# A change to a kernel

A Trainium2 kernel in Tile. Each change is traced through the code before it is run; then its result is given, and at the end why.

## The inputs

From the reference program:

~~~python
D_MODEL = 1024
BATCH = 1
SEQ = 256
DEPTH = 1
GRID_W = 64
CTX_LEN = 256
EPS = 1e-6
POS_BASE = 10000.0
N_MOD = 6
GLA_HEADS = 4
GLA_DK = 64
GLA_DV = 128
GLA_RANK = 16
GLA_GATE_NORM = 16.0
GLA_CHUNK = 64
GLA_QK_W = GLA_HEADS * GLA_DK
GLA_V_W = GLA_HEADS * GLA_DV
HY_WIDTH = D_MODEL - GLA_V_W
HY_ORDER = 2
HY_BANDS = 16
HY_EMB = 2 * HY_BANDS + 1
HY_HIDDEN = 64
HY_SHORT = 3
HY_MIN_DECAY = math.log(1e-2) / 1.5
HY_MAX_DECAY = math.log(1e-2) / 0.3
HY_FILTER_SCALE = 0.02
PROJ_SPLITS = (GLA_QK_W, 2 * GLA_QK_W, 2 * GLA_QK_W + GLA_V_W, 2 * GLA_QK_W + 2 * GLA_V_W,
               2 * GLA_QK_W + 2 * GLA_V_W + GLA_RANK, 2 * GLA_QK_W + 2 * GLA_V_W + 2 * GLA_RANK)
D_IN = 2 * GLA_QK_W + 2 * GLA_V_W + 2 * GLA_RANK + (HY_ORDER + 1) * HY_WIDTH
N_EXPERTS = 16
EC_FACTOR = 2
D_EXPERT = 1024
DEPTH_2 = 2
HEAD_DIM = 64
H_A = D_MODEL // HEAD_DIM
KV_A = 4
G_A = H_A // KV_A
WINDOW_A = 128
BLOCK_A = 128
H_B = D_MODEL // HEAD_DIM
BLOCK_B = 64
RMS_EPS = 1e-6
def setup_inputs(seed=0):
    out = dict(first_inputs(seed))
    for name, value in second_inputs(seed + 1).items():
        if name != "x":
            out[name + "_2"] = value
    return out
def setup_inputs(seed=0):
    import zlib
    import numpy as np
    out = dict(_drawn_inputs(seed))
    spreads = {}
    factors = {'ctx': 3.085,
     'c_ctx': 4.282,
     'norm_mix_g': 4.944,
     'gla_ba_f': 6.787,
     'gla_ba_b': 7.648,
     'gla_norm_g': 8.0,
     'hy_conv_b': 3.664,
     'hy_freq': 8.0,
     'norm_ffn_g': 8.0,
     'norm_mix_2': 3.883,
     'norm_ffn_2': 3.092,
     'norm_final_2': 19.099,
     'sink_a_2': 64.0}
    for name, (base, spread) in spreads.items():
        noise = np.random.default_rng([zlib.crc32(name.encode()), seed]).standard_normal(out[name].shape)
        drawn = base * np.exp(spread * noise) if base else spread * noise
        out[name] = jnp.asarray(drawn.astype(out[name].dtype))
    for name, factor in factors.items():
        out[name] = (out[name] * factor).astype(out[name].dtype)
    return out
~~~

## The kernel

This version passes the check below. Parts that the changes do not touch are left out, as marked.

~~~python
import math
from contextlib import ExitStack
import numpy as np
import concourse.bass as bass
import concourse.tile as tile
from concourse import mybir
F32 = mybir.dt.float32
F32R = mybir.dt.float32r
U32 = mybir.dt.uint32
AF = mybir.ActivationFunctionType
ALU = mybir.AluOpType
AX = mybir.AxisListType
PSUM = bass.MemoryType.PSUM
T = 256
D = 1024
# ... lines 16 to 22 left out
    return np.ascontiguousarray(np.asarray(a), dtype=np.float32)
# ... lines 24 to 57 left out
def _tables():
    f = np.float32
    t = {}
    rows = T // 64
    r = np.repeat(np.arange(rows, dtype=f), 64)
    col = np.tile(np.arange(64, dtype=f), rows)
# ... lines 64 to 75 stand in the diff
    z = np.concatenate([tl, np.cos(fb * w), -np.sin(fb * w)], axis=-1)
    t["z"] = z.T
    deltas = np.abs(np.linspace(math.log(1e-2) / 1.5, math.log(1e-2) / 0.3, 512, dtype=f))
    t["decay"] = np.exp(-tl * deltas).reshape(2, 128, 512).transpose(1, 0, 2).reshape(128, -1)
# ... lines 80 to 82 left out
    bf = (same & (s <= u)) * 1.0
    bb = (same & (s >= u)) * 1.0
# ... lines 85 to 90 left out
    gt = ((s2 > u2) * 1.0).reshape(2, 128, 256).transpose(1, 0, 2).reshape(128, -1)
    lt = ((s2 < u2) * 1.0).reshape(2, 128, 256).transpose(1, 0, 2).reshape(128, -1)
    t["gla"] = np.concatenate([bf - ref_f, bf, bb - ref_b, bb, gf, gb, gt, lt], axis=1) / 16
    ident = np.eye(128)
    rsum = np.zeros((128, 32))
    for q in range(4):
# ... lines 97 to 103 stand in the diff
    da = np.where(dist <= 128, dist, far)
    d1 = np.where(dist <= 64, dist, far)
    d2 = np.where((dist % 4 == 0) & (dist <= 256), dist, far)
    d3 = np.where((dist % 16 == 0) & (dist <= 1024), dist, far)
    A, B = [], []
    for tt in range(2):
        rr = slice(tt * 128, tt * 128 + 128)
        A.append(da[rr])
        B.append(np.concatenate([d1[rr], d2[rr, rr], d3[rr, rr]], axis=1))
    t["dist"] = np.concatenate(A + B, axis=1)
    return {k: np.ascontiguousarray(v, dtype=f) for k, v in t.items()}
def layout(i):
# ... lines 116 to 118 left out
    at = 0
# ... lines 120 to 143 left out
    a["wout"] = _f(_chunks(_tiles(i["w_out"][0])))
# ... lines 145 to 159 left out
    gu, dn = [], []
    for l in range(2):
        g, u = i["w_gate_2"][l], i["w_up_2"][l]
        gu.append(_chunks(_tiles(np.stack([g.reshape(1024, NF, 128), u.reshape(1024, NF, 128)], axis=2).reshape(1024, -1))))
        dn.append(_chunks(_tiles(i["w_down_2"][l])))
    a["gu"] = _f(np.concatenate(gu))
    a["dn"] = _f(np.concatenate(dn))
    return a
def unlayout(o):
# ... lines 169 to 174 stand in the diff
        self.sent = []
    def ahead(self, upto):
        while len(self.sent) < min(upto, len(self.chunks)):
            src = self.chunks[len(self.sent)]
            t = self.alloc("w")
            self.nc.sync.dma_start(t[:, : src.shape[1]], src)
            self.sent.append(t)
    def get(self, n):
        self.ahead(n + self.look)
        return self.sent[n]
def build(tc, I, out, debug=None):
    with ExitStack() as es:
        _build(es, tc, tc.nc, I, out, debug or {})
def _build(es, tc, nc, I, out, debug):
    cp = es.enter_context(tc.tile_pool(name="cp", bufs=1))
# ... lines 190 to 195 left out
    V, S, G, P = nc.vector, nc.scalar, nc.gpsimd, nc.tensor
    def ps():
        return pp.tile([128, 512], F32, tag="ps", name="ps")
    def big(name, dt=F32, shape=(128, 2048)):
        return bp.tile(list(shape), dt, tag="big", name=name)
    def mid(name, dt=F32, shape=(128, 1024)):
        return sp.tile(list(shape), dt, tag="mid", name=name)
    def hlf(name, dt=F32, shape=(128, 512)):
        return kp.tile(list(shape), dt, tag="half", name=name)
    def sml(name, dt=F32, shape=(128, 256)):
        return tp.tile(list(shape), dt, tag="sml", name=name)
    def few(name, n):
        return mp.tile([128, n], F32, tag="few%d" % n, name=name)
    def r(ap):
        return ap.bitcast(F32)
# ... lines 211 to 213 left out
    order = []
    where = {}
    def add(name, arr, lo, hi):
# ... lines 217 to 225 stand in the diff
    add("qkva", I["qkva"], 0, 6)
    add("outa", I["outa"], 0, 4)
    add("gu0", I["gu"], 0, NF)
    add("dn0", I["dn"], 0, 11)
    for j in range(8):
        add("qkb%d" % j, I["qkb"], 3 * j, 3 * j + 3)
# ... lines 232 to 234 left out
    add("dn1", I["dn"], 11, 22)
    st = Stream(nc, big, order, 4)
    def load(t, name, src=None):
        nc.sync.dma_start(t, I[name] if src is None else src)
        return t
# ... lines 240 to 270 stand in the diff
    V.memset(eps, EPS)
    modx = cp.tile([128, 48], F32, name="modx")
    modc = cp.tile([128, 16], F32, name="modc")
    def rsqrt(dst, src, scale):
        S.activation(dst, src, AF.Ln, bias=eps, scale=scale)
        S.activation(dst, dst, AF.Exp, scale=-0.5)
        return dst
    def total(ssum):
        p = ps()
        P.matmul(p[:, :T], ones, ssum, start=True, stop=True)
        return p[:, :T]
# ... lines 282 to 296 stand in the diff
        P.matmul(o, a[1], b[0], start=False, stop=stop)
    def tilew(parts, i):
        hi, lo = parts[i // 8]
        j = (i % 8) * 128
        return hi[:, j:j + 128], lo[:, j:j + 128]
    def hk(hs, k, a=0, b=T):
        return hs[k // 4][:, k % 4, 0, a:b], hs[k // 4][:, k % 4, 1, a:b]
    def hs_tiles(name, n=8):
        return [big("%s%d" % (name, i), F32R, (128, 4, 2, T)) for i in range(-(-n // 4))]
    sc = cp.tile([128, 8, 32], F32, name="sc")
# ... lines 307 to 335 stand in the diff
        rs = rsqrt(sml("rs"), total(ss), 1.0 / D)
# ... lines 337 to 344 stand in the diff
        hs = hs_tiles(name)
        for k in range(0, 8, 2):
            h = hlf("h", F32, (128, 2, T))
            for q in range(2):
                E.tensor_scalar(h[:, q], xn[:, T * (k + q):T * (k + q) + T], ge[:, k + q:k + q + 1],
                                mod[:, k + q:k + q + 1], ALU.mult, ALU.add)
# ... lines 351 to 427 stand in the diff
        for k in range(8):
            hi, lo = w[k // 4]
# ... lines 430 to 449 stand in the diff
                    hi, lo = w[kk // 2]
# ... lines 451 to 459 stand in the diff
        p = ps()
        for d in range(2):
            sts = range(tt, 2) if d == 0 else range(0, tt + 1)
            for q in sts:
                P.matmul(p[:, 256 * d:256 * d + 256], gl(d, q, tt), la["c"][:, q, 256 * d:256 * d + 256],
                         start=(q == sts[0]), stop=(q == sts[-1]))
# ... lines 466 to 472 stand in the diff
            hi, lo = w[k // 4]
# ... lines 474 to 489 stand in the diff
        for m in range(2):
            P.transpose(p[:, 128 * m:128 * m + 128], kT[:, m, 128 * tt:128 * tt + 128], ident)
        ktd = sml("ktd")
# ... lines 493 to 506 left out
        for v, src in ((2, kT), (0, qT)):
# ... lines 508 to 534 left out
        for tt in range(2):
# ... lines 536 to 554 left out
    def scores(d):
        mk = maskf if d == 0 else maskb
        for hp in range(2):
            p = ps()
            rr = slice(64 * hp, 64 * hp + 64)
            for tt in range(2):
                for h2 in range(2):
                    o = 256 * tt + 128 * h2
                    cc = slice(128 * tt, 128 * tt + 128)
                    P.matmul(p[:, o:o + 128], E[d][rr, h2, 2, cc], E[d][rr, h2, 0, cc], start=True, stop=True)
# ... lines 565 to 573 stand in the diff
        state_step(m // 2)
    G.tensor_add(scm[0], scm[0], scm[1])
    state_step(2)
    to_tc(0)
# ... lines 578 to 584 stand in the diff
                hi, lo = w[kk // 2]
# ... lines 586 to 592 stand in the diff
        for h in range(4):
            P.matmul(po[tt][:, 128 * h:128 * h + 128], scm[0][:, tt, h, :], vx[:, tt, 128 * h:128 * h + 128],
# ... lines 595 to 600 left out
                             sst[:, n if d == 0 else 3 - n, d, h // 2, :], start=False, stop=(h == 3 and d == 1))
        for h in range(4):
# ... lines 603 to 608 stand in the diff
            V.scalar_tensor_tensor(gs[:, tt, cs], po[tt][:, cs], r8[:, 4 * tt + h:4 * tt + h + 1], gs[:, tt, cs],
                                   ALU.mult, ALU.mult)
    yT = [big("yT%d" % i, F32R, (128, 4, 2, T)) for i in range(2)]
    for h in range(4):
        p = ps()
        for tt in range(2):
# ... lines 615 to 617 left out
    def spectrum(src, o, half):
        cs = slice(256 * half, 256 * half + 256)
        pu = [ps(), ps()]
        for z in range(2):
            for ft in range(2):
                for tt in range(2):
                    P.matmul(pu[z][:, 256 * ft:256 * ft + 256], dft[:, z, tt, 128 * ft:128 * ft + 128],
                             src[:, tt, cs], start=(tt == 0), stop=(tt == 1))
        kr, ks = spec[o][:, 0, :, cs], spec[o][:, 1, :, cs]
        ur, us = (q.rearrange("p (a b) -> p a b", a=2) for q in pu)
        y = mid("Y", F32, (128, 2, 2, 256))
        for z, (a, b, op) in enumerate(((kr, ks, ALU.subtract), (ks, kr, ALU.add))):
            t = hlf("Yt", F32, (128, 2, 256))
            V.tensor_mul(y[:, z], ur, a)
            V.tensor_mul(t, us, b)
# ... lines 633 to 645 stand in the diff
    for half in range(2):
        p = ps()
# ... lines 648 to 709 stand in the diff
    V.reciprocal(den, den)
    for tt in range(2):
        V.tensor_scalar(aff[:, tt, :], aff[:, tt, :], den[:, tt:tt + 1], None, ALU.mult)
    p = ps()
    for tt in range(2):
# ... lines 715 to 720 stand in the diff
        V.match_replace(wk, m8, wk, -1.0)
    V.tensor_scalar(wk, wk, 0.0, None, ALU.is_lt)
    p = ps()
    for tt in range(2):
        P.transpose(p[:, 16 * tt:16 * tt + 16], wk[:, 128 * tt:128 * tt + 128], ident[:16, :16])
    mt = cp.tile([128, 2, 16], F32, name="mt")
    V.tensor_copy(mt.rearrange("p a b -> p (a b)"), p[:, :32])
    p = ps()
    for tt in range(2):
        for q in range(tt + 1):
# ... lines 731 to 749 stand in the diff
        for tt in range(2):
# ... lines 751 to 757 stand in the diff
            self.g, self.pre = g, pre
            self.hs = hs_tiles("hs")
            self.acc = {}
        def add(self, name, sq):
            if name in self.acc:
                a = sml("ssq")
                G.tensor_add(a, self.acc[name], sq)
                sq = a
            self.acc[name] = sq
        def put(self, k, xk):
            hi, lo = hk(self.hs, k)
# ... lines 769 to 777 left out
        def finish(self, cols):
            shapes = [("row", sml("rs"), T)] + ([("col", few("rc", 2), 2)] if cols else [])
            self.r1 = {}
            for kind, dst, n in shapes:
# ... lines 782 to 791 left out
                if self.pre is not None:
# ... lines 793 to 799 left out
                    dst = dst2
# ... lines 801 to 809 left out
    for e in range(NEXP):
        pwT = sml("pwT")
        p = ps()
        for tt in range(2):
# ... lines 814 to 818 left out
        gu = ps()
# ... lines 820 to 836 left out
        for n in range(4):
            w = st.get(where["down%d" % e] + n)
            for kk in range(2):
                k = 2 * n + kk
                q = k % 4
                for dh in range(2):
                    P.matmul(y2[dh][32 * q:32 * q + 32, :], hT[:, k % 2, 32 * (k // 2):32 * (k // 2) + 32],
                             w[:, 1024 * kk + 512 * dh:1024 * kk + 512 * dh + 512], start=(k < 4), stop=(k >= 4))
        ye = mid("ye", F32, (128, 2, 512))
        S.copy(ye[:, 0], y2[0])
# ... lines 847 to 852 stand in the diff
            P.matmul(p[:, :T], ye[:, m // 4, 128 * (m % 4):128 * (m % 4) + 128], pwT, start=True, stop=True)
            V.scalar_tensor_tensor(acc[:, m, :], p[:, :T], modx[:, 40 + m:41 + m], acc[:, m, :], ALU.mult, ALU.add)
            if feed is not None:
                feed.put(m, acc[:, m, :])
    dump("x2", acc)
    dist = big("dist", F32, (128, 512 + 1024))
    load(dist, "dist")
    feed.finish(True)
    for k in range(8):
        V.scalar_tensor_tensor(x[:, k, :], x[:, k, :], vcol("gfin", k), feed.r1["row"], ALU.mult, ALU.mult)
    dump("xb2", x)
# ... lines 864 to 875 stand in the diff
        for ks in (range(0, late), range(late, nk)):
            while step is not None and live and ks.start == late:
                step()
            for o, first in items:
                for k in ks:
                    mm3(o, tw(first + k), hk(hs, k), k == 0, k == nk - 1)
# ... lines 882 to 888 stand in the diff
            o = [ps()[:, :T] for _ in range(n)]
            group(tw, hs, [(o[i], (m + i) * nk) for i in range(n)], nk, late if m == 0 else None, step)
            for i in range(n):
                xk = x[:, m + i, :]
                if scale is None:
                    V.tensor_add(xk, xk, o[i])
                else:
                    t = sml("t")
                    V.tensor_mul(t, o[i], scale)
                    V.tensor_add(xk, xk, t)
                if feed is not None:
                    feed.put(m + i, xk)
            m += n
# ... lines 902 to 908 stand in the diff
            if f == 0:
                feed.finish(False)
            sg = sml("sg")
            V.tensor_mul(sg, pg_, feed.row)
            S.activation(sg, sg, AF.Silu)
# ... lines 914 to 922 left out
    def attend(j, heads, W, score, values, ao, sink, wait):
        neg, den = few("neg", 4), few("dn4", 4)
        prob = big("prob", F32, (128, 4, 512))
        for tt in range(2):
# ... lines 927 to 945 left out
        for _ in range(wait):
# ... lines 947 to 949 left out
        for hl in range(2):
# ... lines 951 to 962 left out
        for _ in zip(*gens):
            pass
        hi, lo = hk(ao, j)
        S.copy(hi, o[:, :T])
        V.tensor_sub(lo, o[:, :T], r(hi))
        done.append(j)
        yield
    def step():
        for g in list(live):
            if next(g, "end") == "end":
# ... lines 973 to 984 stand in the diff
        for k in range(8):
            hi, lo = w[k // 4]
            c = (k % 4) * 256
            mm3(p[:, :256], hk(hs, k, 128 * tt, 128 * tt + 128), (hi[:, c:c + 256], lo[:, c:c + 256]), k == 0, k == 7)
        S.mul(vA[:, tt, :], p[:, :256], feed.col[:, tt:tt + 1])
# ... lines 990 to 1009 left out
    nxt = Feed(lambda k: vcol("gf0", k))
# ... lines 1011 to 1013 left out
    nxt = Feed(lambda k: vcol("gm1", k))
# ... lines 1015 to 1017 left out
    hs = feed.hs
    ao = hs_tiles("ao")
    done.clear()
    def attend_b(j, qk, vb):
        def score(p, hl, tt):
            rr = slice(64 * hl, 64 * hl + 64)
            tw = slice(128 * tt, 128 * tt + 128)
# ... lines 1025 to 1027 left out
        def values(oo, hl, pT):
# ... lines 1029 to 1031 left out
            for g in (1, 2):
                for tt in range(2):
                    P.matmul(oo[:, 128 * tt:128 * tt + 128], vb[:, tt, 128 * g + 64 * hl:128 * g + 64 * hl + 64],
                             pT[:, 1, 256 * (g - 1) + 128 * tt:256 * (g - 1) + 128 * tt + 128],
                             start=False, stop=(g == 2 and tt == 1))
                    yield
# ... lines 1038 to 1044 stand in the diff
            if j == 0 and m == 0:
                feed.finish(True)
            V.tensor_mul(qk[:, m, :], p, feed.row)
            step()
# ... lines 1049 to 1064 stand in the diff
        live.append(attend_b(j, qk, vb))
    nxt = Feed(lambda k: vcol("gf1", k))
    project("outb", ao, 8, nxt, None, step, len(done))
    dump("xB", x)
    feed = nxt
    nxt = Feed(lambda k: vcol("gfin2", k))
# ... lines 1071 to 1092 left out
~~~

## The check

Each version is built for the chip and then run in the instruction-level simulator with its race detector on. The run must end, and the outputs must be finite and agree with the reference within bounds. A version can fail by a data race, a semaphore race, a deadlock, NaN or inf, wrong values, a read of memory that it has not written, or a refusal by the build. The simulator fills memory that was never written with NaN and refuses most reads of bytes that still belong to an earlier tile. Tile gives a tile its slot at its first write; tiles of one tag take their slots in the order in which the code first writes them, while other ready work may be reordered; a deadlock over slots is found when the kernel is built.

## Change 1, to the kernel above

~~~diff
--- before.py
+++ after.py
@@ -64,12 +64,13 @@
     omega = (1.0 / (f(10000.0) ** (np.arange(256, dtype=f) / f(256)))).astype(f)
     er, ec = r[:, None] * omega, col[:, None] * omega
     pos = np.concatenate([np.sin(er), np.cos(er), np.sin(ec), np.cos(ec)], axis=-1).astype(f)
-    t["pos"] = pos.T.reshape(8, 128, T).transpose(1, 0, 2).reshape(128, -1)
+    pt = pos.T.reshape(8, 128, 4, 64).transpose(1, 0, 2, 3)
+    t["pos"] = np.concatenate([pt[:, :4, :, 0].reshape(128, -1), pt[:, 4:, 0, :].reshape(128, -1)], axis=1)
     n = np.arange(256, dtype=np.float64)
     ang = 2 * np.pi * ((n[:, None] * n[None, :]) % 511) / 511
-    wgt = np.where(n == 0, 1.0, 2.0)[:, None] / 511
-    mats = [np.cos(ang), np.sin(ang), wgt * np.cos(ang), wgt * np.sin(ang)]
+    mats = [np.cos(ang), np.sin(ang)]
     t["dft"] = np.stack([m.reshape(2, 128, 256) for m in mats]).transpose(2, 0, 1, 3).reshape(128, -1)
+    wgt = (np.where(n == 0, 1.0, 2.0) / 511).reshape(2, 128).T
     tl = np.linspace(0.0, 1.0, T, dtype=f)[:, None]
     w = (f(2.0 * math.pi) * np.arange(T, dtype=f)[:, None] / f(T)).astype(f)
     fb = np.linspace(1e-4, 15, 16, dtype=f)[None, :]
@@ -97,7 +98,7 @@
         rsum[32 * q + np.arange(32), np.arange(32)] = 1.0
     iota = np.broadcast_to(np.arange(32)[None, :] / 16.0, (128, 32))
     t["misc"] = np.concatenate(
-        [ident, bf, bb, rsum, iota], axis=1)
+        [ident, bf, bb, rsum, iota, wgt], axis=1)
     tok = (4 * np.arange(64)[None, :] + np.arange(4)[:, None]).reshape(-1)
     dist = np.abs(tok[:, None] - tok[None, :]).astype(np.float64)
     far = 1e30
@@ -169,6 +170,7 @@
     o = np.asarray(o).reshape(128, 8, 4, 64)
     return np.ascontiguousarray(o.transpose(3, 2, 1, 0).reshape(1, T, D))
 LOOK1, LOOK2, LOOK3 = 8, 13, 4
+LNEXP = "natural_log_exp_and_others"
 class Stream:
     def __init__(self, nc, alloc, chunks, look):
         self.nc, self.alloc, self.chunks, self.look = nc, alloc, chunks, look
@@ -217,9 +219,12 @@
         where[name] = len(order)
         order.extend(arr[n] for n in range(lo, hi))
     add("ada0", I["ada"], 0, 8)
-    add("win", I["win"], 0, 12)
-    add("ada1", I["ada"], 8, 24)
+    add("win", I["win"], 0, 8)
+    add("ada4", I["ada"], 8, 10)
+    add("win8", I["win"], 8, 12)
+    add("ada5", I["ada"], 10, 20)
     add("wout", I["wout"], 0, 4)
+    add("ada10", I["ada"], 20, 24)
     for e in range(NEXP):
         for n in ("gate", "up", "down"):
             add("%s%d" % (n, e), I["e_" + n], 4 * e, 4 * e + 4)
@@ -240,31 +245,32 @@
     vec = load(cp.tile([128, I["vec"].shape[1]], F32, name="vec"), "vec")
     wa33 = load(mid("wa33", F32, (33, 512 + 256 + 64)), "wa33")
     w2 = load(sml("w2", F32, (64, 64)), "w64", I["w64"][:, :64])
-    st.ahead(1)
-    xT = big("xT", F32, (128, 8, T))
-    xf = load(xT.rearrange("p a b -> p (a b)"), "xT")
-    pos = load(big("pos"), "pos")
-    st.ahead(3)
+    misc = load(cp.tile([128, 450], F32, name="misc"), "misc")
     w3 = load(big("w3", F32, (64, 2048)), "w64", I["w64"][:, 64:])
     dec = mid("dec", F32, (128, 2, 512))
     load(dec.rearrange("p a b -> p (a b)"), "decay")
     hyb = load(mid("hyb", F32, (1, 1024)), "hybias")
-    misc = load(cp.tile([128, 448], F32, name="misc"), "misc")
+    st.ahead(2)
+    xT = big("xT", F32, (128, 8, T))
+    xf = load(xT.rearrange("p a b -> p (a b)"), "xT")
+    pos = load(hlf("pos", F32, (128, 16 + 256)), "pos")
     st.ahead(4)
-    cx = load(big("cx"), "ctxT")
-    dft = big("dft", F32, (128, 4, 2, 256))
+    dft = mid("dft", F32, (128, 2, 2, 256))
     load(dft.rearrange("p a b c -> p (a b c)"), "dft")
-    wain = cp.tile([128, 8, 32], F32, name="wain")
-    load(wain.rearrange("p a b -> p (a b)"), "wa_in")
-    gla = load(big("gla", F32, (128, 6 * 128 + 1024)), "gla")
-    wrt = cp.tile([128, 8, 16], F32, name="wrt")
-    load(wrt.rearrange("p a b -> p (a b)"), "router")
+    def late_loads():
+        cx = load(big("cx"), "ctxT")
+        wain = hlf("wain", F32, (128, 8, 32))
+        load(wain.rearrange("p a b -> p (a b)"), "wa_in")
+        gla = load(big("gla", F32, (128, 6 * 128 + 1024)), "gla")
+        wrt = cp.tile([128, 8, 16], F32, name="wrt")
+        load(wrt.rearrange("p a b -> p (a b)"), "router")
+        return cx, wain, gla, wrt
     def vcol(name, k=0, n=1):
         a = VEC[name][0] + k
         return vec[:, a:a + n]
     ident = misc[:, 0:128]
     maskf, maskb = misc[:, 128:256], misc[:, 256:384]
-    rsum, iota = misc[:, 384:416], misc[:, 416:448]
+    rsum, iota, wgt = misc[:, 384:416], misc[:, 416:448], misc[:, 448:450]
     ones = cp.tile([128, 128], F32, name="ones")
     V.memset(ones, 1.0)
     eps = cp.tile([128, 1], F32, name="eps")
@@ -282,15 +288,23 @@
     def split(dst, src):
         S.copy(dst[0], src)
         V.tensor_sub(dst[1], src, r(dst[0]))
-    def wsplit(n, size=2048):
-        w = st.get(n)
-        res = []
-        for a in range(0, size, 1024):
-            b = min(a + 1024, size)
-            hl = big("whl", F32R, (128, 2, 1024))
-            split((hl[:, 0, :b - a], hl[:, 1, :b - a]), w[:, a:b])
-            res.append((hl[:, 0], hl[:, 1]))
-        return res
+    split_parts = {}
+    def pre(n):
+        if n not in split_parts:
+            w = st.get(n)
+            size = order[n].shape[1]
+            split_parts[n] = []
+            step = 1024 if size == 2048 else size // 2
+            for a in range(0, size, step):
+                b = a + step
+                hl = big("whl", F32R, (128, 2, 1024))
+                split((hl[:, 0, :b - a], hl[:, 1, :b - a]), w[:, a:b])
+                split_parts[n].append((hl[:, 0], hl[:, 1]))
+    def wsplit(n, nxt=None):
+        pre(n)
+        if nxt is not None:
+            pre(nxt)
+        return split_parts.pop(n)
     def mm3(o, a, b, start, stop):
         P.matmul(o, a[0], b[0], start=start, stop=False)
         P.matmul(o, a[0], b[1], start=False, stop=False)
@@ -307,29 +321,78 @@
     V.memset(sc, 0.0)
     S.activation(sc[:, :, 0:1], vcol("c", 0, 8).unsqueeze(2), AF.Silu)
     S.activation(sc[:, :, 1:2], vcol("cctx", 0, 8).unsqueeze(2), AF.Silu)
-    def ada(first, n0, n1):
-        pm = ps()
-        for n in range(n0, n1):
-            pa = ps()
-            for kh in range(2):
-                w = st.get(where[first] + 2 * n + kh)
-                for kk in range(4):
-                    P.matmul(pa[32 * kk:32 * kk + 32, :], sc[:, 4 * kh + kk, :], w[:, 512 * kk:512 * kk + 512],
-                             start=(kh == 0), stop=(kh == 1))
-            sa = hlf("sa")
-            S.copy(sa, pa)
-            for cb in range(4):
-                j = 4 * (n - n0) + cb
-                P.matmul(pm[:, 2 * j:2 * j + 2], sa[:, 128 * cb:128 * cb + 128], rsum[:, 0:2], start=True, stop=True)
-        m = 4 * (n1 - n0)
-        v = pm[:, :2 * m].rearrange("p (a b) -> p a b", b=2)
-        V.tensor_add(modx[:, 4 * n0:4 * n1].unsqueeze(2), v[:, :, 0:1], vcol("bada", 4 * n0, m).unsqueeze(2))
-        if n0 == 0:
-            V.tensor_add(modc.unsqueeze(2), v[:, :, 1:2], vcol("bada", 0, 16).unsqueeze(2))
-    where["ada1"] -= 8
-    ada("ada0", 0, 4)
-    V.tensor_add(xf, xf, pos)
-    def xnorm(src, dst, name):
+    def ada(n, first):
+        pa, pm = ps(), ps()
+        for kh in range(2):
+            w = st.get(first + kh)
+            for kk in range(4):
+                P.matmul(pa[32 * kk:32 * kk + 32, :], sc[:, 4 * kh + kk, :], w[:, 512 * kk:512 * kk + 512],
+                         start=(kh == 0), stop=(kh == 1))
+        sa = hlf("sa")
+        S.copy(sa, pa)
+        for cb in range(4):
+            P.matmul(pm[:, 2 * cb:2 * cb + 2], sa[:, 128 * cb:128 * cb + 128], rsum[:, 0:2], start=True, stop=True)
+        v = pm[:, :8].rearrange("p (a b) -> p a b", b=2)
+        V.tensor_add(modx[:, 4 * n:4 * n + 4].unsqueeze(2), v[:, :, 0:1], vcol("bada", 4 * n, 4).unsqueeze(2))
+        if n < 4:
+            V.tensor_add(modc[:, 4 * n:4 * n + 4].unsqueeze(2), v[:, :, 1:2], vcol("bada", 4 * n, 4).unsqueeze(2))
+    fb = cp.tile([64, 2], F32, name="fb")
+    V.tensor_mul(fb[:, 0:1], vcol("freq")[:64], vcol("b1")[:64])
+    V.tensor_mul(fb[:, 1:2], vcol("freq")[:64], vcol("b2")[:64])
+    MAGIC = 1.5 * 2.0 ** 23
+    TWO_PI = 2 * math.pi
+    c1 = 6.28125
+    c2 = float(np.float32(np.round((TWO_PI - c1) * 2 ** 21) / 2 ** 21))
+    c3 = TWO_PI - c1 - c2
+    hd = None
+    for layer in range(2):
+        p = ps()
+        if layer == 0:
+            P.matmul(p[:64, :T], wa33[:, 768:832], wa33[:, 512:768], start=True, stop=True)
+        else:
+            P.matmul(p[:64, :T], w2, hd, start=True, stop=True)
+        ar = sml("ar", F32, (64, T))
+        V.tensor_scalar(ar, p[:64, :T], vcol("freq")[:64], fb[:, layer:layer + 1], ALU.mult, ALU.add)
+        kk = sml("kk", F32, (64, T))
+        V.tensor_scalar(kk, ar, 1.0 / TWO_PI, MAGIC, ALU.mult, ALU.add)
+        V.tensor_scalar(kk, kk, MAGIC, None, ALU.subtract)
+        for cc in (c1, c2, c3):
+            V.scalar_tensor_tensor(ar, kk, -cc, ar, ALU.mult, ALU.add)
+        V.tensor_scalar(ar, ar, 3.1415925, -3.1415925, ALU.min, ALU.max)
+        hd = sml("hd", F32, (64, T))
+        last_sin = S.activation(hd, ar, AF.Sin)
+    with tc.issue_after(last_sin.ins):
+        S.preload_act_table_set(LNEXP)
+    filt = [big("filt%d" % i, F32, (128, 4, 512)) for i in range(2)]
+    def taps(o):
+        for q in (2 * o, 2 * o + 1):
+            for tt in range(2):
+                p = ps()
+                P.matmul(p, hd[:, 128 * tt:128 * tt + 128], w3[:, 512 * q:512 * q + 512], start=True, stop=True)
+                V.tensor_mul(filt[tt][:, q, :], p, dec[:, tt, :])
+        V.tensor_add(filt[0][0:1, 2 * o, :], filt[0][0:1, 2 * o, :], hyb[:, 512 * o:512 * o + 512])
+        V.memset(filt[0][0:1, 2 * o + 1, :], 0.0)
+        hsum = big("hsum", F32, (128, 2, 2, 512))
+        for tt in range(2):
+            V.tensor_add(hsum[:, 0, tt, :], filt[tt][:, 2 * o, :], filt[tt][:, 2 * o + 1, :])
+            G.tensor_sub(hsum[:, 1, tt, :], filt[tt][:, 2 * o, :], filt[tt][:, 2 * o + 1, :])
+        return hsum
+    spec = [big("spec%d" % o, F32, (128, 2, 2, 512)) for o in range(2)]
+    def spectra(o, hsum):
+        for z in range(2):
+            for ft in range(2):
+                p = ps()
+                for tt in range(2):
+                    P.matmul(p, dft[:, z, tt, 128 * ft:128 * ft + 128], hsum[:, z, tt, :], start=(tt == 0), stop=(tt == 1))
+                S.mul(spec[o][:, z, ft, :], p, wgt[:, ft:ft + 1])
+    hs0 = taps(0)
+    ada(0, where["ada0"])
+    V.tensor_add(xT[:, 0:4].rearrange("p k (r c) -> p (k r) c", r=4), xT[:, 0:4].rearrange("p k (r c) -> p (k r) c", r=4),
+                 pos[:, 0:16, None].to_broadcast([128, 16, 64]))
+    for k in range(4, 8):
+        V.tensor_add(xT[:, k].rearrange("p (r c) -> p r c", r=4), xT[:, k].rearrange("p (r c) -> p r c", r=4),
+                     pos[:, None, 16 + 64 * (k - 4):16 + 64 * (k - 3)].to_broadcast([128, 4, 64]))
+    def xnorm(src, dst):
         S.activation(dst, src, AF.Square)
         ss = sml("ss")
         V.tensor_reduce(ss, dst.rearrange("p (k t) -> p t k", k=8), AX.X, ALU.add)
@@ -337,8 +400,6 @@
         V.tensor_mul(dst.rearrange("p (k t) -> p k t", k=8), src.rearrange("p (k t) -> p k t", k=8),
                      rs[:, None, :].to_broadcast([128, 8, T]))
         return dst
-    xn = xnorm(xf, pos, "x")
-    cn = xnorm(cx, big("cn"), "c")
     def modulated(xn, mod, name, E):
         ge = few("ge", 8)
         V.scalar_tensor_tensor(ge, mod[:, 8:16], 1.0, vcol("gmix", 0, 8), ALU.add, ALU.mult)
@@ -351,77 +412,55 @@
             d = hs[k // 4][:, k % 4:k % 4 + 2]
             split((d[:, :, 0], d[:, :, 1]), h)
         return hs
-    hc = modulated(cn, modc, "hc", G)
+    ada(1, where["ada0"] + 2)
+    xn = xnorm(xf, big("xn"))
+    spectra(0, hs0)
+    hs1 = taps(1)
+    ada(2, where["ada0"] + 4)
+    cx, wain, gla, wrt = late_loads()
+    spectra(1, hs1)
+    ada(3, where["ada0"] + 6)
     hx = modulated(xn, modx, "hx", V)
-    fb = cp.tile([64, 2], F32, name="fb")
-    V.tensor_mul(fb[:, 0:1], vcol("freq")[:64], vcol("b1")[:64])
-    V.tensor_mul(fb[:, 1:2], vcol("freq")[:64], vcol("b2")[:64])
-    MAGIC = 1.5 * 2.0 ** 23
-    TWO_PI = 2 * math.pi
-    c1 = 6.28125
-    c2 = float(np.float32(np.round((TWO_PI - c1) * 2 ** 21) / 2 ** 21))
-    c3 = TWO_PI - c1 - c2
-    hd = None
-    for layer in range(2):
-        p = ps()
-        if layer == 0:
-            P.matmul(p[:64, :T], wa33[:, 768:832], wa33[:, 512:768], start=True, stop=True)
-        else:
-            P.matmul(p[:64, :T], w2, hd, start=True, stop=True)
-        ar = sml("ar", F32, (64, T))
-        V.tensor_scalar(ar, p[:64, :T], vcol("freq")[:64], fb[:, layer:layer + 1], ALU.mult, ALU.add)
-        kk = sml("kk", F32, (64, T))
-        V.tensor_scalar(kk, ar, 1.0 / TWO_PI, None, ALU.mult)
-        V.tensor_scalar(kk, kk, MAGIC, None, ALU.add)
-        V.tensor_scalar(kk, kk, MAGIC, None, ALU.subtract)
-        for cc in (c1, c2, c3):
-            V.scalar_tensor_tensor(ar, kk, -cc, ar, ALU.mult, ALU.add)
-        V.tensor_scalar(ar, ar, 3.1415925, -3.1415925, ALU.min, ALU.max)
-        hd = sml("hd", F32, (64, T))
-        S.activation(hd, ar, AF.Sin)
-    filt = [big("filt%d" % i, F32, (128, 4, 512)) for i in range(2)]
-    for q in range(4):
+    wah = [hlf("wah%d" % z, F32R, (128, 8 * 32 + 96)) for z in range(2)]
+    for z in range(2):
+        V.memset(wah[z][:, 256:].bitcast(F32), 0.0)
+    split([t[:, :256] for t in wah], wain.rearrange("p a b -> p (a b)"))
+    lacx = big("la", F32, (128, 2, 2, 512))
+    la = {"c": lacx[:, 0], "x": lacx[:, 1]}
+    def gates(n, hs):
+        p = ps()
+        for k in range(8):
+            mm3(p[:, :T], (wah[0][:, 32 * k:32 * k + 128], wah[1][:, 32 * k:32 * k + 128]), hk(hs, k), k == 0, k == 7)
+        aT = sml("aT", F32, (33, T))
+        V.memset(aT[32:33, :], 1.0)
+        V.tensor_copy(aT[0:32, :], p[0:32, :T])
+        yield
         for tt in range(2):
             p = ps()
-            P.matmul(p, hd[:, 128 * tt:128 * tt + 128], w3[:, 512 * q:512 * q + 512], start=True, stop=True)
-            V.tensor_mul(filt[tt][:, q, :], p, dec[:, tt, :])
-    spec = [big("spec%d" % o, F32, (128, 2, 2, 512)) for o in range(2)]
-    for o in range(2):
-        V.tensor_add(filt[0][0:1, 2 * o, :], filt[0][0:1, 2 * o, :], hyb[:, 512 * o:512 * o + 512])
-        V.memset(filt[0][0:1, 2 * o + 1, :], 0.0)
-        hsum = big("hsum", F32, (128, 2, 2, 512))
-        for tt in range(2):
-            G.tensor_add(hsum[:, 0, tt, :], filt[tt][:, 2 * o, :], filt[tt][:, 2 * o + 1, :])
-            G.tensor_sub(hsum[:, 1, tt, :], filt[tt][:, 2 * o, :], filt[tt][:, 2 * o + 1, :])
-        for z in range(2):
-            for ft in range(2):
-                p = ps()
-                for tt in range(2):
-                    P.matmul(p, dft[:, z, tt, 128 * ft:128 * ft + 128], hsum[:, z, tt, :], start=(tt == 0), stop=(tt == 1))
-                S.copy(spec[o][:, z, ft, :], p)
-    wah = big("wah", F32R, (128, 2, 8, 128))
-    G.memset(wah.bitcast(F32), 0.0)
-    split((wah[:, 0, :, 0:32], wah[:, 1, :, 0:32]), wain)
-    aT = {}
-    for n, hs in (("c", hc), ("x", hx)):
-        p = ps()
-        for k in range(8):
-            mm3(p[:, :T], (wah[:, 0, k, :], wah[:, 1, k, :]), hk(hs, k), k == 0, k == 7)
-        aT[n] = sml("aT", F32, (33, T))
-        V.memset(aT[n][32:33, :], 1.0)
-        V.tensor_copy(aT[n][0:32, :], p[0:32, :T])
-    lacx = big("la", F32, (128, 2, 2, 512))
-    la = {"c": lacx[:, 0], "x": lacx[:, 1]}
-    for n in ("c", "x"):
-        for tt in range(2):
-            p = ps()
-            P.matmul(p, aT[n][:, 128 * tt:128 * tt + 128], wa33[:, 0:512], start=True, stop=True)
+            P.matmul(p, aT[:, 128 * tt:128 * tt + 128], wa33[:, 0:512], start=True, stop=True)
             l = hlf("l")
             S.activation(l, p, AF.Abs)
             S.activation(l, l, AF.Exp, scale=-1.0)
             S.activation(l, l, AF.Ln, bias=1.0)
             V.scalar_tensor_tensor(la[n][:, tt, :], p, 0.0, l, ALU.min, ALU.subtract)
-    w = wsplit(where["win"])
+        yield
+    gx = gates("x", hx)
+    next(gx)
+    pre(where["win"])
+    cn = xnorm(cx, big("cn"))
+    hc = modulated(cn, modc, "hc", G)
+    next(gx)
+    w = wsplit(where["win"], where["win"] + 1)
+    kT = hlf("kT", F32, (128, 2, T))
+    for m in range(2):
+        p = ps()
+        for k in range(8):
+            hi, lo = w[k // 4]
+            j = (k % 4) * 256 + 128 * m
+            mm3(p[:, :T], (hi[:, j:j + 128], lo[:, j:j + 128]), hk(hx, k), k == 0, k == 7)
+        S.copy(kT[:, m, :], p[:, :T])
+    gc = gates("c", hc)
+    next(gc)
     kc = hlf("kc", F32, (128, 2, T))
     for tt in range(2):
         p = ps()
@@ -430,20 +469,23 @@
             j = (k % 4) * 256
             mm3(p[:, :256], hk(hc, k, 128 * tt, 128 * tt + 128), (hi[:, j:j + 256], lo[:, j:j + 256]), k == 0, k == 7)
         V.tensor_copy(kc[:, tt, :], p[:, :256])
-    kT = hlf("kT", F32, (128, 2, T))
-    for m in range(2):
-        p = ps()
-        for k in range(8):
-            hi, lo = w[k // 4]
-            j = (k % 4) * 256 + 128 * m
-            mm3(p[:, :T], (hi[:, j:j + 128], lo[:, j:j + 128]), hk(hx, k), k == 0, k == 7)
-        S.copy(kT[:, m, :], p[:, :T])
+    next(gc)
+    E = [big("E%d" % d, F32, (128, 2, 3, T)) for d in range(2)]
+    def decays(d):
+        for dt in range(2):
+            for tt in range(2):
+                p = ps()
+                P.matmul(p[:, :256], la["x"][:, tt, 256 * d + 128 * dt:256 * d + 128 * dt + 128],
+                         gla[:, 256 * d:256 * d + 256], start=True, stop=True)
+                ts_ = slice(128 * tt, 128 * tt + 128)
+                S.activation(E[d][:, dt, 0:2, ts_], p[:, :256].rearrange("p (a b) -> p a b", a=2), AF.Exp)
+                S.activation(E[d][:, dt, 2, ts_], p[:, :128], AF.Exp, scale=-1.0)
     vc = mid("vc", F32, (128, 2, 512))
     vx = mid("vx", F32, (128, 2, 512))
     pv = [ps() for _ in range(4)]
     for n in range(2):
-        w = wsplit(where["win"] + 1 + n)
-        for i, hs in enumerate((hc, hx)):
+        w = wsplit(where["win"] + 1 + n, where["win"] + 2 + n)
+        for i, hs in enumerate((hx, hc)):
             for tt in range(2):
                 for kk in range(4):
                     k = 4 * n + kk
@@ -451,9 +493,10 @@
                     j = (kk % 2) * 512
                     mm3(pv[2 * i + tt], hk(hs, k, 128 * tt, 128 * tt + 128), (hi[:, j:j + 512], lo[:, j:j + 512]),
                         k == 0, k == 7)
-    for tt in range(2):
-        S.copy(vc[:, tt, :], pv[tt])
-        V.tensor_copy(vx[:, tt, :], pv[2 + tt])
+        decays(n)
+    for tt in range(2):
+        S.copy(vx[:, tt, :], pv[tt])
+        V.tensor_copy(vc[:, tt, :], pv[2 + tt])
     gl = lambda d, q, tt: gla[:, 768 + 512 * d + 256 * q + 128 * tt:768 + 512 * d + 256 * q + 128 * tt + 128]
     ec = mid("ec", F32, (128, 2, 2, T))
     for tt in range(2):
@@ -466,7 +509,7 @@
         S.activation(ec[:, tt].rearrange("p a b -> p (a b)"), p, AF.Exp)
         G.tensor_mul(ec[:, tt], ec[:, tt], kc[:, tt, None, :].to_broadcast([128, 2, 256]))
     qT = hlf("qT", F32, (128, 2, T))
-    w = wsplit(where["win"] + 3)
+    w = wsplit(where["win"] + 3, where["win"] + 4)
     for m in range(2):
         p = ps()
         for k in range(8):
@@ -474,16 +517,6 @@
             j = (k % 4) * 256 + 128 * m
             mm3(p[:, :T], (hi[:, j:j + 128], lo[:, j:j + 128]), hk(hx, k), k == 0, k == 7)
         S.mul(qT[:, m, :], p[:, :T], 0.125)
-    E = [big("E%d" % d, F32, (128, 2, 3, T)) for d in range(2)]
-    for d in range(2):
-        for dt in range(2):
-            for tt in range(2):
-                p = ps()
-                P.matmul(p[:, :256], la["x"][:, tt, 256 * d + 128 * dt:256 * d + 128 * dt + 128],
-                         gla[:, 256 * d:256 * d + 256], start=True, stop=True)
-                ts_ = slice(128 * tt, 128 * tt + 128)
-                S.activation(E[d][:, dt, 0:2, ts_], p[:, :256].rearrange("p (a b) -> p a b", a=2), AF.Exp)
-                S.activation(E[d][:, dt, 2, ts_], p[:, :128], AF.Exp, scale=-1.0)
     ke = mid("ke", F32, (128, 2, 2, T))
     for tt in range(2):
         p = ps()
@@ -565,9 +598,8 @@
             V.copy_predicated(scm[d].rearrange("p a (b c) s -> p (a b) c s", c=2)[:, :, hp, :],
                               mk.bitcast(U32)[:, None, :].to_broadcast([128, 4, 128]),
                               p.rearrange("p (a b) -> p a b", b=128))
-    hy0 = where["win"] + 4
     for m in range(0, 4, 2):
-        w = wsplit(hy0 + m // 2)
+        w = wsplit(where["win"] + 4 + m // 2, where["win"] + 5 + m // 2)
         hy_proj(m, w)
         hy_proj(m + 1, w)
         scores(m // 2)
@@ -578,7 +610,7 @@
     gs = mid("gs", F32, (128, 2, 512))
     pg = [ps(), ps()]
     for n in range(2):
-        w = wsplit(where["win"] + 6 + n)
+        w = wsplit(where["win"] + 6 + n, where["win"] + 7 if n == 0 else None)
         for tt in range(2):
             for kk in range(4):
                 k = 4 * n + kk
@@ -586,7 +618,9 @@
                 j = (kk % 2) * 512
                 mm3(pg[tt], hk(hx, k, 128 * tt, 128 * tt + 128), (hi[:, j:j + 512], lo[:, j:j + 512]), k == 0, k == 7)
     for tt in range(2):
-        S.activation(gs[:, tt, :], pg[tt], AF.Silu)
+        last_silu = S.activation(gs[:, tt, :], pg[tt], AF.Silu)
+    with tc.issue_after(last_silu.ins):
+        S.preload_act_table_set(LNEXP)
     ss8, r8 = few("ss8", 8), few("r8", 8)
     po = [ps(), ps()]
     for tt in range(2):
@@ -603,6 +637,8 @@
             jk = sml("jk", F32, (128, 128))
             S.activation(jk, po[tt][:, 128 * h:128 * h + 128], AF.Square, accum_out=ss8[:, 4 * tt + h:4 * tt + h + 1])
     rsqrt(r8, ss8, 1.0 / 128)
+    ada(4, where["ada4"])
+    pre(where["win8"])
     for tt in range(2):
         for h in range(4):
             cs = slice(128 * h, 128 * h + 128)
@@ -633,13 +669,13 @@
             G.tensor_tensor(y[:, z], y[:, z], t, op)
         return y
     for m in range(4, 8, 2):
-        w = wsplit(hy0 + 2 + m // 2)
+        w = wsplit(where["win8"] + (m - 4) // 2, where["win8"] + (m - 2) // 2)
         hy_proj(m, w)
         hy_proj(m + 1, w)
     to_tc(1)
     ys = [spectrum(tct[:, 0], 0, half) for half in range(2)]
     for m in range(8, 12, 2):
-        w = wsplit(hy0 + 2 + m // 2)
+        w = wsplit(where["win8"] + (m - 4) // 2, where["win8"] + 3)
         hy_proj(m, w)
         hy_proj(m + 1, w)
     zt = mid("zt", F32, (128, 2, 512))
@@ -648,62 +684,81 @@
         for tt in range(2):
             for ft in range(2):
                 for z in range(2):
-                    P.matmul(p[:, 256 * tt:256 * tt + 256], dft[:, 2 + z, ft, 128 * tt:128 * tt + 128], ys[half][:, z, ft, :],
+                    P.matmul(p[:, 256 * tt:256 * tt + 256], dft[:, z, ft, 128 * tt:128 * tt + 128], ys[half][:, z, ft, :],
                              start=(ft == 0 and z == 0), stop=(ft == 1 and z == 1))
         cs = slice(256 * half, 256 * half + 256)
         V.tensor_mul(zt[:, :, cs], p.rearrange("p (a b) -> p a b", a=2), tct[:, 1, :, cs])
-    ada("ada1", 4, 6)
-    ys = [spectrum(zt, 1, half) for half in range(2)]
-    ada("ada1", 6, 10)
+        ada(5 + half, where["ada5"] + 2 * half)
+    ys = []
+    for half in range(2):
+        ys.append(spectrum(zt, 1, half))
+        ada(7 + half, where["ada5"] + 4 + 2 * half)
+    ada(9, where["ada5"] + 8)
+    st.look = LOOK1
+    pre(where["wout"])
+    pre(where["wout"] + 1)
     for half in range(2):
         for cc in range(2):
             c = 2 * half + cc
             p = ps()
             for ft in range(2):
                 for z in range(2):
-                    P.matmul(p[:, :T], ys[half][:, z, ft, 128 * cc:128 * cc + 128], dft[:, 2 + z, ft, :],
+                    P.matmul(p[:, :T], ys[half][:, z, ft, 128 * cc:128 * cc + 128], dft[:, z, ft, :],
                              start=(ft == 0 and z == 0), stop=(ft == 1 and z == 1))
             yh = sml("yh")
             V.tensor_mul(yh, p[:, :T], u[2][:, c, :])
             split((yT[1][:, c, 0], yT[1][:, c, 1]), yh)
-    ada("ada1", 10, 12)
-    st.look = LOOK1
+    ge = few("ge", 8)
+    V.scalar_tensor_tensor(ge, modx[:, 32:40], 1.0, vcol("gffn", 0, 8), ALU.add, ALU.mult)
+    xg = big("xg", F32, (128, 8, T))
+    pt = [[ps() for q in range(2)] for tt in range(2)]
+    ht = [big("ht%d" % i, F32R, (128, 2, 1024)) for i in range(2)]
     sumsq = None
-    for m0 in range(0, 8, 4):
-        ws = [wsplit(where["wout"] + m0 // 2 + i) for i in range(2)]
-        pm = [ps() for _ in range(4)]
-        for kh in range(2):
-            for q in range(4):
-                for k in range(4 * kh, 4 * kh + 4):
-                    mm3(pm[q][:, :T], tilew(ws[q // 2], 8 * (q % 2) + k), hk(yT, k), k == 0, k == 7)
-        for q in range(4):
+    pm = {}
+    def wout_part(m0, kh):
+        ws = [wsplit(where["wout"] + m0 // 2)]
+        for q in range(2):
             m = m0 + q
-            V.scalar_tensor_tensor(xT[:, m, :], pm[q][:, :T], modx[:, 16 + m:17 + m], xT[:, m, :], ALU.mult, ALU.add)
+            if m not in pm:
+                pm[m] = ps()
+            for k in range(8):
+                mm3(pm[m][:, :T], tilew(ws[0], 8 * q + k), hk(yT, k), k == 0, k == 7)
+    for m0 in range(0, 8, 2):
+        if m0 < 4:
+            pre(where["wout"] + m0 // 2 + 2)
+        wout_part(m0, 0)
+        for m in (m0, m0 + 1):
+            V.scalar_tensor_tensor(xT[:, m, :], pm[m][:, :T], modx[:, 16 + m:17 + m], xT[:, m, :], ALU.mult, ALU.add)
             sq = sml("sq")
             S.activation(sq, xT[:, m, :], AF.Square)
+            S.mul(xg[:, m, :], xT[:, m, :], ge[:, m:m + 1])
             if sumsq is None:
                 sumsq = sq
             else:
                 a = sml("ssq")
                 V.tensor_add(a, sumsq, sq)
                 sumsq = a
+            for tt in range(2):
+                P.transpose(pt[tt][m // 4][:, 128 * (m % 4):128 * (m % 4) + 128], xg[:, m, 128 * tt:128 * tt + 128], ident)
+        pm.clear()
     dump("x1", xT)
-    rs = rsqrt(sml("rs"), total(sumsq), 1.0 / D)
-    ge = few("ge", 8)
-    V.scalar_tensor_tensor(ge, modx[:, 32:40], 1.0, vcol("gffn", 0, 8), ALU.add, ALU.mult)
-    hn = big("hn", F32, (128, 8, T))
+    p = ps()
+    for tt in range(2):
+        P.matmul(p[:, tt:tt + 1], sumsq[:, 128 * tt:128 * tt + 128], ones[:, 0:1], start=True, stop=True)
+    rc = rsqrt(few("rc1", 2), p[:, :2], 1.0 / D)
+    pl = ps()
+    for tt in range(2):
+        for k in range(8):
+            P.matmul(pl[:, 16 * tt:16 * tt + 16], xg[:, k, 128 * tt:128 * tt + 128], wrt[:, k, :], start=(k == 0), stop=(k == 7))
     for k in range(8):
-        V.scalar_tensor_tensor(hn[:, k, :], xT[:, k, :], ge[:, k:k + 1], rs, ALU.mult, ALU.mult)
-        S.activation(hn[:, k, :], hn[:, k, :], AF.Identity, bias=modx[:, 24 + k:25 + k])
-    acc = big("acc", F32, (128, 8, T))
-    G.tensor_copy(acc.rearrange("p k (r i) -> p k r i", r=4), xT.rearrange("p k (i r) -> p k r i", r=4))
-    p = ps()
-    for tt in range(2):
-        for k in range(8):
-            P.matmul(p[:, 16 * tt:16 * tt + 16], hn[:, k, 128 * tt:128 * tt + 128], wrt[:, k, :], start=(k == 0), stop=(k == 7))
+        P.matmul(pl[:, 32:48], modx[:, 24 + k:25 + k].to_broadcast([128, 128]), wrt[:, k, :], start=(k == 0), stop=(k == 7))
+    lsh = cp.tile([128, 16], F32, name="lsh")
+    V.tensor_copy(lsh, pl[:, 32:48])
+    lg = cp.tile([128, 2, 16], F32, name="lg")
+    for tt in range(2):
+        V.scalar_tensor_tensor(lg[:, tt], pl[:, 16 * tt:16 * tt + 16], rc[:, tt:tt + 1], lsh, ALU.mult, ALU.add)
     aff = cp.tile([128, 2, 16], F32, name="aff")
     mx, den = few("mx", 2), few("den", 2)
-    lg = p[:, :32].rearrange("p (a b) -> p a b", a=2)
     V.tensor_reduce(mx, lg, AX.X, ALU.max, negate=True)
     for tt in range(2):
         S.activation(aff[:, tt, :], lg[:, tt, :], AF.Exp, bias=mx[:, tt:tt + 1], accum_out=den[:, tt:tt + 1])
@@ -715,6 +770,12 @@
         P.transpose(p[:16, 128 * tt:128 * tt + 128], aff[:, tt, :], ident)
     wk = sml("wk", F32, (16, T))
     V.tensor_copy(wk, p[:16, :T])
+    for tt in range(2):
+        for q in range(2):
+            cs = slice(512 * q, 512 * q + 512)
+            S.mul(ht[0][:, tt, cs], pt[tt][q], rc[:, tt:tt + 1])
+    ada(10, where["ada10"])
+    ada(11, where["ada10"] + 2)
     m8 = cp.tile([16, 8], F32, name="m8")
     for _ in range(4):
         V.max(m8, wk)
@@ -731,19 +792,18 @@
             P.matmul(p[:, 16 * tt:16 * tt + 16], gl(1, q, tt), mt[:, q, :], start=(q == 0), stop=(q == tt))
     key = cp.tile([128, 2, 16], F32, name="key")
     V.tensor_scalar(key, mt, -1000.0, 1000.0, ALU.mult, ALU.add)
+    for tt in range(2):
+        for q in range(2):
+            cs = slice(512 * q, 512 * q + 512)
+            V.scalar_tensor_tensor(ht[1][:, tt, cs], pt[tt][q], rc[:, tt:tt + 1], r(ht[0][:, tt, cs]), ALU.mult, ALU.subtract)
     kf = key.rearrange("p a b -> p (a b)")
     V.tensor_add(kf, kf, p[:, :32])
     hot = mid("hot", F32R, (128, 2, 16, 32))
     for tt in range(2):
         V.tensor_tensor(hot[:, tt], key[:, tt, :, None].to_broadcast([128, 16, 32]),
                         iota[:, None, :].to_broadcast([128, 16, 32]), ALU.is_equal)
-    ht = [big("ht%d" % i, F32R, (128, 2, 1024)) for i in range(2)]
-    for tt in range(2):
-        for q in range(2):
-            p = ps()
-            for k in range(4):
-                P.transpose(p[:, 128 * k:128 * k + 128], hn[:, 4 * q + k, 128 * tt:128 * tt + 128], ident)
-            split((ht[0][:, tt, 512 * q:512 * q + 512], ht[1][:, tt, 512 * q:512 * q + 512]), p)
+    acc = big("acc", F32, (128, 8, T))
+    G.tensor_copy(acc.rearrange("p k (r i) -> p k r i", r=4), xT.rearrange("p k (i r) -> p k r i", r=4))
     xs = [big("xs%d" % i, F32, (128, 4, 512)) for i in range(2)]
     for k in range(8):
         p = ps()
@@ -751,7 +811,10 @@
             for z in range(2):
                 P.matmul(p, ht[z][:, tt, 128 * k:128 * k + 128], hot[:, tt].rearrange("p a b -> p (a b)"),
                          start=(tt == 0 and z == 0), stop=(tt == 1 and z == 1))
-        (V.tensor_copy if k % 2 else S.copy)(xs[k // 4][:, k % 4, :], p)
+        if k % 2:
+            V.tensor_scalar(xs[k // 4][:, k % 4, :], p, modx[:, 24 + k:25 + k], None, ALU.add)
+        else:
+            S.activation(xs[k // 4][:, k % 4, :], p, AF.Identity, bias=modx[:, 24 + k:25 + k])
     st.look = LOOK2
     class Feed:
         def __init__(self, g, pre=None):
@@ -847,6 +910,7 @@
         V.tensor_copy(ye[:, 1], y2[1])
         if e == NEXP - 1:
             st.look = LOOK3
+            pre(where["qkva"])
             feed = Feed(lambda k: gpre[:, k:k + 1], lambda k: vcol("gfin", k))
         for m in range(8):
             p = ps()
@@ -864,12 +928,13 @@
     live = []
     done = []
     class Tiles:
-        def __init__(self, name):
-            self.at, self.parts = where[name], {}
+        def __init__(self, name, n):
+            self.at, self.n, self.parts = where[name], n, {}
         def __call__(self, i):
             c = i // 16
             if c not in self.parts:
-                self.parts[c] = wsplit(self.at + c)
+                nxt = self.at + c + 1
+                self.parts[c] = wsplit(self.at + c, nxt if nxt < len(order) and order[nxt].shape[1] else None)
             return tilew(self.parts[c], i % 16)
     def group(tw, hs, items, nk=8, late=None, step=None):
         late = nk if late is None else late
@@ -882,7 +947,7 @@
                 if step is not None:
                     step()
     def project(name, hs, nk, feed, scale, step=None, late=None, lead=3):
-        tw = Tiles(name)
+        tw = Tiles(name, 0)
         m = 0
         while m < 8:
             n = min(lead, 8 - m)
@@ -902,7 +967,7 @@
             lead = 1
     def ffn(l, feed, nxt):
         hid = hs_tiles("hid", NF)
-        tw = Tiles("gu%d" % l)
+        tw = Tiles("gu%d" % l, 0)
         for f in range(NF):
             pg_, pu_ = ps()[:, :T], ps()[:, :T]
             group(tw, feed.hs, [(pg_, 16 * f), (pu_, 16 * f + 8)], 8, 7 if f == 0 else None)
@@ -973,12 +1038,12 @@
                 live.remove(g)
     hs = feed.hs
     kA = mid("kA", F32, (128, 2, T))
-    tw = Tiles("qkva")
+    tw = Tiles("qkva", 0)
     o = [ps()[:, :T] for _ in range(2)]
     group(tw, hs, [(o[m], 8 * m) for m in range(2)], 8, 7)
     for m in range(2):
         V.tensor_mul(kA[:, m, :], o[m], feed.row)
-    w = wsplit(where["qkva"] + 1)
+    w = wsplit(where["qkva"] + 1, where["qkva"] + 2)
     vA = mid("vA", F32, (128, 2, 256))
     for tt in range(2):
         p = ps()
@@ -1038,7 +1103,7 @@
         return attend(j, (2 * j, 2 * j + 1), 512, score, values, ao, False, 2)
     for j in range(8):
         qk = big("qk", F32, (128, 6, T))
-        tw = Tiles("qkb%d" % j)
+        tw = Tiles("qkb%d" % j, 0)
         for m in range(6):
             p = ps()[:, :T]
             group(tw, hs, [(p, 8 * m)], 8)
@@ -1049,16 +1114,15 @@
         vb = mid("vb", F32, (128, 2, 384))
         pv = [ps(), ps()]
         for n in range(2):
-            w = st.get(where["vb%d" % j] + n)
+            c = where["vb%d" % j] + n
+            w = wsplit(c, c + 1)
             for kk in range(4):
-                if kk % 2 == 0:
-                    hl = big("whl", F32R, (128, 2, 1024))
-                    hi, lo = hl[:, 0], hl[:, 1]
-                    split((hi[:, :768], lo[:, :768]), w[:, 384 * kk:384 * kk + 768])
                 k = 4 * n + kk
-                c = 384 * (kk % 2)
+                hi, lo = w[kk // 2]
+                o = 384 * (kk % 2)
                 for tt in range(2):
-                    mm3(pv[tt][:, :384], hk(hs, k, 128 * tt, 128 * tt + 128), (hi[:, c:c + 384], lo[:, c:c + 384]), k == 0, k == 7)
+                    mm3(pv[tt][:, :384], hk(hs, k, 128 * tt, 128 * tt + 128), (hi[:, o:o + 384], lo[:, o:o + 384]),
+                        k == 0, k == 7)
             step()
         for tt in range(2):
             S.mul(vb[:, tt, :], pv[tt][:, :384], feed.col[:, tt:tt + 1])
~~~

### Trace

1. The diff, hunk by hunk.
- `pos`, `dft`, `wgt`, `misc`: `pos` shrinks to 272 columns, `dft` to two matrices, and `misc` gains 2 columns.
- `order`: `win` and `ada` chunks are interleaved.
- Loads: `pos`, `wain` move to tag "half" and `dft` to "mid"; `late_loads` appears.
- `pre`/`wsplit`: a chunk is split one step ahead into "whl" tiles of tag "big".
- `ada(n, first)` makes one 512-column block with two "ps" banks. Filter work comes first; table preloads are added.
- `xT` plus `pos` by broadcast; `wah` becomes two half tiles; `gates` is a generator; `E` is made in `decays`.
- `wout`, router and gather use `xg`, `pt`, `rc`, `lsh`, and the shift is added at `xs`.
- `Tiles` gets a second argument and splits ahead; `vb` uses `wsplit`.

2. Do the tables still mean the same? `pos.T` reshapes to (8,128,4,64), token = 64r + c. Chunks 0 to 3 depend only on r, giving 16 columns indexed 4k + r; `xT[:, 0:4]` viewed as `(k r) c` uses that index. Chunks 4 to 7 depend only on c and sit at `16 + 64 * (k - 4)`. Total 16 + 256 = 272, the tile's width.

3. The inverse transform lost its weights. The old rows were `wgt[:, None] * cos(ang)`, one weight per frequency. The new code does `S.mul(spec[o][:, z, ft, :], p, wgt[:, ft:ft + 1])`, with frequency on partitions, and `wgt.reshape(2, 128).T` gives [128, 2]. `spectrum` is linear in `spec` in both z parts, so the factor carries over. `misc` is 3·128 + 32 + 32 + 2 = 450 columns, matching the tile.

4. Stream positions. `ada0` is 0 to 7, `win` 8 to 15, `ada4` 16 and 17, `win8` 18 to 21, `ada5` 22 to 31, `wout` 32 to 35, `ada10` 36 to 39. Uses: `ada(0..3)` at 0, 2, 4, 6; `ada(4)` at 16; `ada(5)`, `ada(6)` at 22, 24; `ada(7)`, `ada(8)` at 26, 28; `ada(9)` at 30; `ada(10)`, `ada(11)` at 36, 38. Hyena: m = 4, 6, 8, 10 give `win8` + 0, 1, 2, 3, formerly `win` + 8 to 11. At m = 10 the chunk and its successor are both `win8 + 3`; `pre` finds it present and it is then popped once.

5. Are modulation columns written before use? `hx` reads 0 to 15 after `ada(3)`. `wout` reads 16 to 23 from blocks 4 and 5. `ge` reads 32 to 39 after `ada(9)`. The shift reads 24 to 31 from blocks 6 and 7. Columns 40 to 47 come from `ada(10)` and `ada(11)`, traced before the experts. Every reader is behind its writer.

6. Can `wah` expose unwritten bytes? The last slice is 32·7 + 128 = 352 = 8·32 + 96. Columns 0 to 255 come from `split`, 256 to 351 from `V.memset`. Output rows 32 and up mix other chunks' weights, but only `p[0:32, :T]` is copied.

7. `vx` and `vc` swap places: `enumerate((hx, hc))` puts x in `pv[0..1]`, and the copies were swapped to match. During `decays`, `pv` holds four banks and each `p` is short-lived.

8. PSUM in the `wout` part. `pt` holds four banks through `ht[1]`. Beside them stand two `pm` banks per trip, then `p`, `pl`, and `pa` with `pm` in `ada`. The bank total is at most six or so at a moment if tag "ps" covers the eight banks; its bufs line is left out, though the old code already held four `pv` banks at once. Four transposes fill each `pt` bank at disjoint columns; each may clear bits, as PSUM facts in the Trainium skill state, but not data, and nothing accumulates there. The three groups in `pl` run one after another on TensorE, so a later `start` meets only finished sums.

9. Does the factoring keep the router right? Old input: x·ge·rs + shift. New logits: `rc` times xg·wrt plus `lsh`, where the broadcast `modx` column as stationary operand puts shift·wrt on every partition. `rc` comes from `sumsq` against a ones column, tokens on partitions. `ht[0]` is rc·pt rounded, `ht[1]` is `pt*rc - ht[0]`, with one PSUM tensor input only, which VectorE allows. The shift enters once, at `xs`; each of 16·32 slots is one token, since four `V.max` rounds of eight select 32. The values agree.

10. Slot order: can splitting ahead block the work that frees slots? In `wsplit(c, c + 1)` the matmuls of chunk c need only tiles first written earlier. If `pre(c + 1)` finds no "big" slot, those matmuls are still ready work and release chunk c, unless the values they read wait on a "big" tile first written later, as the late matmuls of `project("outb", ...)` wait on the last `prob`. For `vb`, size 1536 gives step 768, and `w[kk // 2]` at `384 * (kk % 2)` addresses the same bytes as before. The last chunk has `nxt == len(order)` and passes None.

11. Tag "half": `wah` ×2 live until `gc`, with `h` of `hc` and `kT` passing between. That needs three slots; two would lock, because `gc` needs `hc`. The pool's bufs line is left out. In "mid", `dft` now lives until the last inverse; that bufs line is also left out. For `few2`, `rc` joins `mx` and `den`; should only two slots exist, `ht` does not depend on `den`, so `rc` is released by ready work.

12. Names: `hn` and the old `rs` have no printed reader left. `pre` inside `Feed.__init__` is a parameter and local. The fused `kk` multiply-add still rounds to an integer at the magic constant, as VectorE computes in fp32. `preload_act_table_set` affects tables only; the Trainium skill says a pass puts a load before every activation needing one.

13. Forecast: arithmetic, indices and order close on printed lines. The riskiest new access is the `wah` slice to column 352, closed by the memset of `256:`. The remaining exposure is slot counts in "half" and "mid", a build-time deadlock if either pool is small; nothing printed shows that. A pass is expected.

Verdict before the run: it passes the check (chance of passing: 71 in 100).

### Result

The version passed the check.

## Why change 1 passed

A near version read memory that it had not written, or went out of bounds:

~~~text
RuntimeError: Attempt to read data for sbuf tensor modx_108 (id: 22) accessed memory that's partially uninitialized
~~~

From that version to this one:

~~~diff
--- before.py
+++ after.py
@@ -694,4 +694,5 @@
         ys.append(spectrum(zt, 1, half))
         ada(7 + half, where["ada5"] + 4 + 2 * half)
+    ada(9, where["ada5"] + 8)
     st.look = LOOK1
     pre(where["wout"])
@@ -774,5 +775,4 @@
             cs = slice(512 * q, 512 * q + 512)
             S.mul(ht[0][:, tt, cs], pt[tt][q], rc[:, tt:tt + 1])
-    ada(9, where["ada5"] + 8)
     ada(10, where["ada10"])
     ada(11, where["ada10"] + 2)
~~~

`modx` is filled four columns at a time: `V.tensor_add(modx[:, 4 * n:4 * n + 4].unsqueeze(2), ...)`, so block 8 writes columns 32 to 35 and block 9 writes 36 to 39. The router rework moves a reader of these ahead of the `wout` loop: `V.scalar_tensor_tensor(ge, modx[:, 32:40], 1.0, vcol("gffn", 0, 8), ALU.add, ALU.mult)`, because `xg` is scaled by `ge` inside that loop. The read is covered by `ada(7 + half, where["ada5"] + 4 + 2 * half)`, whose second trip is block 8, and then by `ada(9, where["ada5"] + 8)`, before `st.look = LOOK1`.

The near version had the block 9 call only after the `S.mul(ht[0]...)` loop, behind `ge`. Eight columns were then read with four of them never written, which fits "partially uninitialized" on `modx`. The message does not name the instruction, but the code does: the `ge` read is the only reader of columns 36 to 39 between the two places of the call, every line there is printed, and the call's place is all that differs.

The rule comes from the check and from Tile's tracing of dependencies: a read is ordered only after writes that stand before it in the code. A write placed later cannot supply it.

The trace in hindsight. The forecast was right. Step 5 decided it: "`ge` reads 32 to 39 after `ada(9)`" is exactly the order that the near version lacks, and the recount agrees (blocks 8 and 9 cover 32 to 39).

Step 13 chose the `wah` slice as the riskiest access; the near run failed at another place, in `modx`, which step 5 had already closed.

Steps 8 and 11 rested on left-out bufs lines for "ps", "half" and "mid". The pass settles those doubts for the build: no deadlock over slots was found. It settles nothing about a chip.

To carry over. When a change splits one table's computation into blocks and moves a reader of that table earlier, list each reader's column range and check that every block covering it is called before that reader in the code.
